# A change to a kernel

A Trainium2 kernel in raw Bass. Each change is traced through the code before it is run; then its result is given, and at the end why.

## The inputs

From the reference program:

~~~python
D_MODEL = 1024
BATCH = 1
SEQ = 512
DEPTH = 2
CTX_LEN = 256
GRID_W = 64
D_MIX = D_MODEL
CONV_CH = D_MIX // 2
RET_HEADS = 4
RET_DK = (D_MIX - CONV_CH) // RET_HEADS
RET_DV = RET_DK
RET_W = RET_HEADS * RET_DV
N_PROJ = 3 * CONV_CH + 4 * RET_W
CHUNK = 128
ROPE_BASE = 10000.0
PEER_HEADS = 8
N_KEYS = 128
N_EXPERTS = N_KEYS * N_KEYS
PEER_TOPK = 16
PEER_DK = 256
PEER_HALF = PEER_DK // 2
PEER_BLOCK = 128
ALPHA = float((2 * DEPTH) ** 0.25)
BETA = float((8 * DEPTH) ** -0.25)
LN_EPS = 1e-5
GN_EPS = 1e-5
kernel_name = 'hybrid_conv_retention_peer_dit'
_drawn_inputs = setup_inputs
def setup_inputs(seed: int = 0) -> dict:
    key = jax.random.key(seed)
    ks = jax.random.split(key, 17)
    n = jax.random.normal
    f32 = jnp.float32
    col_scale = jnp.concatenate([
        jnp.ones((2 * CONV_CH,), f32), jnp.full((CONV_CH,), BETA, f32),
        jnp.ones((2 * RET_W,), f32), jnp.full((RET_W,), BETA, f32),
        jnp.ones((RET_W,), f32)])
    return {
        'x': n(ks[0], (BATCH, SEQ, D_MODEL), f32),
        'c': n(ks[1], (BATCH, D_MODEL), f32),
        'ctx': n(ks[2], (BATCH, CTX_LEN, D_MODEL), f32),
        'c_ctx': n(ks[3], (D_MODEL,), f32),
        'w_mod': n(ks[4], (DEPTH, D_MODEL, 6 * D_MODEL), f32) * D_MODEL ** -0.5,
        'b_mod': 0.02 * n(ks[5], (DEPTH, 6 * D_MODEL), f32),
        'w_in': n(ks[6], (DEPTH, D_MODEL, N_PROJ), f32) * (D_MODEL ** -0.5) * col_scale,
        'conv_w': n(ks[7], (DEPTH, CONV_CH, 3), f32) * 3 ** -0.5,
        'w_out': n(ks[8], (DEPTH, D_MIX, D_MODEL), f32) * (D_MIX ** -0.5) * BETA,
        'ln1_g': 1.0 + 0.02 * n(ks[9], (DEPTH, D_MODEL), f32),
        'ln1_b': 0.02 * n(ks[10], (DEPTH, D_MODEL), f32),
        'peer_wq': n(ks[11], (DEPTH, D_MODEL, PEER_HEADS * PEER_DK), f32) * D_MODEL ** -0.5,
        'peer_keys': n(ks[12], (DEPTH, 2, N_KEYS, PEER_HALF), f32) * PEER_HALF ** -0.5,
        'peer_u': n(ks[13], (DEPTH, N_EXPERTS, D_MODEL), f32) * D_MODEL ** -0.5,
        'peer_v': n(ks[14], (DEPTH, N_EXPERTS, D_MODEL), f32) * BETA,
        'ln2_g': 1.0 + 0.02 * n(ks[15], (DEPTH, D_MODEL), f32),
        'ln2_b': 0.02 * n(ks[16], (DEPTH, D_MODEL), f32),
    }
def setup_inputs(seed=0):
    import zlib
    import numpy as np
    out = dict(_drawn_inputs(seed))
    spreads = {}
    factors = {}
    for name, (base, spread) in spreads.items():
        noise = np.random.default_rng([zlib.crc32(name.encode()), seed]).standard_normal(out[name].shape)
        drawn = base * np.exp(spread * noise) if base else spread * noise
        out[name] = jnp.asarray(drawn.astype(out[name].dtype))
    for name, factor in factors.items():
        out[name] = (out[name] * factor).astype(out[name].dtype)
    return out
~~~

## The kernel

This version passes the check below. Parts that the changes do not touch are left out, as marked.

~~~python
from contextlib import ExitStack
import concourse.bass as bass
from concourse import mybir
F32 = mybir.dt.float32
F16 = mybir.dt.float16
U32 = mybir.dt.uint32
ALU = mybir.AluOpType
ACT = mybir.ActivationFunctionType
AX = mybir.AxisListType
P = 128
D = 1024
KC = D // P
SEQ, CTX = 512, 256
LAT_B, CTX_B = SEQ // P, CTX // P
NBLK = LAT_B + CTX_B
TOK = NBLK * P
DEPTH = 2
GRID = 64
CONV = D // 2
CCT = CONV // P
HEADS = 4
NCOL = 7 * CCT
ALPHA = float((2 * DEPTH) ** 0.25)
EPS = 1e-5
# ... lines 25 to 32 stand in the diff
GRP = 4
# ... lines 34 to 36 left out
FIRST = (CCT, 2 * CCT, 0)
S_G = 1024.0
INV = 1.0 / (S_H * S_U)
STRIP1, STRIP2 = SEQ + 384, SEQ + 128
# ... lines 41 to 53 stand in the diff
        def sem(name):
            return ctx.enter_context(nc.semaphore(name))
        layer_sems = []
        def persem(name):
            layer_sems.append(sem(name))
            return layer_sems[-1:] * DEPTH
        x = sb("x", [P, NBLK, D])
        ident = sb("ident", [P, P])
        iota = sb("iota", [P, P])
        perm = sb("perm", [P, P])
        cT = sb("cT", [P, KC, 2])
        sT = sb("sT", [P, KC, 2])
# ... lines 66 to 68 left out
        lng = sb("lng", [P, D])
        lnb = sb("lnb", [P, D])
# ... lines 71 to 76 left out
        MODB = 15104
        arena = sb("arena", [P, ARENA])
        at = [0]
        def take(*shape, dt=F32, where=None):
            n = 1
            for s in shape:
                n *= s
            words = n if dt != F16 else n // 2
            a = at[0] if where is None else where
            assert a + words <= ARENA, (a, words)
            if where is None:
                at[0] = a + words
            v = arena[:, a:a + words]
            if dt != F32:
                v = v.bitcast(dt)
            if len(shape) == 1:
                return v
            names = "abcd"[:len(shape)]
            return v.rearrange(f"p ({' '.join(names)}) -> p {' '.join(names)}",
# ... lines 96 to 104 stand in the diff
        catT = hT
        hh = take(KC, TOK, dt=F16)
        hl = take(KC, TOK, dt=F16)
        v_nat = take(NBLK, CONV)
        g_nat = take(NBLK, CONV)
        big = at[0]
        wv = take(KC, CONV)
# ... lines 112 to 117 stand in the diff
        ropeS = take(SEQ)
        convw = take(CCT, 3)
        split_at = at[0]
        wvh, wvl, wgh, wgl = (take(KC, CONV, dt=F16) for _ in range(4))
        at[0] = split_at
        wrh = [take(KC, P, dt=F16) for _ in range(3)]
        wrl = [take(KC, P, dt=F16) for _ in range(3)]
# ... lines 125 to 127 left out
        y_sb = take(TOK)
        at[0] = rest
        q_raw = take(SEQ)
        k_raw = take(SEQ)
# ... lines 132 to 141 stand in the diff
        sv = take(NBLK, PH, 2, TOPK)
        si = take(NBLK, PH, 2, TOPK)
        after_s = at[0]
        wq = [take(KC, P) for _ in range(2)]
# ... lines 146 to 154 left out
        at[0] = 0
# ... lines 156 to 169 left out
        at[0] = after_s
        routeT = take(4, P, dt=F16)
        at[0] += P
        hot_at = at[0]
# ... lines 174 to 177 left out
        after_oh = at[0]
        at[0] = 0
        facc = take(NBLK, D)
        at[0] = after_h
# ... lines 182 to 188 stand in the diff
        assert at[0] == after_hot
        vsh = take(GRP, D, dt=F16)
        vsl = take(GRP, D, dt=F16)
        actb = [actb0, take(TOK)]
# ... lines 193 to 200 left out
        ps = [ctx.enter_context(nc.psum_tensor(f"ps{i}", [P, 512], F32)) for i in range(8)]
# ... lines 202 to 206 left out
        out_done = sem("out_done")
        dve_chain = sem("dve_chain")
# ... lines 209 to 219 stand in the diff
        tr_mm = [persem(f"tr_mm{k}_") for k in range(2)]
        tr_dve = [persem(f"tr_dve{k}_") for k in range(2)]
        tr_act = [persem(f"tr_act{k}_") for k in range(2)]
# ... lines 223 to 227 left out
        wrl_ok = persem("wrl_ok")
# ... lines 229 to 238 left out
        strip_in = persem("strip_in")
        qk_mm = persem("qk_mm")
        qk_ev = persem("qk_ev")
        rot_mm = persem("rot_mm")
        rope_ok = persem("rope_ok")
        sc_mm = persem("sc_mm")
        p_ok = persem("p_ok")
# ... lines 246 to 248 left out
        ret_ok = persem("ret_ok")
        retT_mm = persem("retT_mm")
        head_ok = persem("head_ok")
# ... lines 252 to 254 left out
        lnx_ok = [persem(f"lnx_ok{k}_") for k in range(2)]
# ... lines 256 to 294 left out
        v_mm = persem("v_mm")
# ... lines 296 to 301 stand in the diff
            def link(self, ins):
                self.n += 1
                ins.then_inc(self.s, 1)
                self.eng.wait_ge(self.s, self.n)
            def clear(self):
                if self.n:
                    self.eng.sem_clear(self.s)
                    self.n = 0
        class Stages:
            def __init__(self, eng):
                self.eng, self.n = eng, 0
            def end(self):
# ... lines 314 to 319 stand in the diff
        def new_layer(sp):
            nums = sorted(s.num for s in layer_sems)
# ... lines 322 to 329 stand in the diff
            stages = Stages(sp)
            def mod_load(run, n, s):
                sp.wait_ge(mod_ok[0], n + (NMG * run + 1))
# ... lines 333 to 340 stand in the diff
                if l == 0:
# ... lines 342 to 350 stand in the diff
                    sp.dma_start(modt[0:NMOD, r, :], t["mod"][l, r].rearrange("(a b) -> a b", b=P)).then_inc(modt_in[l], 16)
                for r in range(2 if l == 0 else 1):
                    gate_row(l, r, 2, rows_in)
                sp.dma_start(lng[:, :], t["ln"][l, 0:1, :].to_broadcast([P, D])).then_inc(rows_in[l], 16)
                sp.dma_start(lnb[:, :], t["ln"][l, 1:2, :].to_broadcast([P, D])).then_inc(rows_in[l], 16)
            def w_tile(dst, l, tile, s):
                sp.dma_start(dst, t["w_in"][l, ds(tile)].rearrange("g p a b -> (g p) a b")).then_inc(s, 16)
# ... lines 358 to 406 left out
            def experts(l):
                NB = blocks_of(l)
                def load_u(n, s):
                    sp.wait_ge(ul_ok[l], n + 1)
                    sp.dma_start(uraw[s], t["peer_u"][l, ds(n)].rearrange("g p a b -> (g p) a b")).then_inc(u_in[s][l], 16)
                def load_v(n, s):
                    sp.wait_ge(vl_ok[l], n + 1)
                    sp.dma_start(vraw[s], t["peer_v"][l, ds(n)].rearrange("g p a -> (g p) a")).then_inc(v_in[s][l], 16)
                def group(g, more, mod):
# ... lines 416 to 423 stand in the diff
                        if more or e < GRP - 1:
                            load_v(n + 1, (e + 1) % 2)
                        if more or e < GRP - 2:
# ... lines 427 to 436 left out
                sp.dma_start(lng[:, :], t["ln"][l, 2:3, :].to_broadcast([P, D])).then_inc(rows2_in[l], 16)
# ... lines 438 to 444 stand in the diff
                pass
# ... lines 446 to 452 stand in the diff
        @block.tensor
        def _(pe):
            stages = Stages(pe)
            def mm(out, lhsT, rhs, start, stop):
                return pe.matmul(out, lhsT, rhs, start=start, stop=stop)
            def mm3(out, a, b, start, stop):
                mm(out, a[0], b[0], start, False)
# ... lines 460 to 477 stand in the diff
                last.then_inc(modt_mm[l], 1)
# ... lines 479 to 492 left out
            def mixer(l):
# ... lines 494 to 508 left out
                with pe.Fori(0, CCT) as i:
                    pe.wait_ge(conv_ok[l], i + 1)
                    for r in range(3):
                        pe.wait_ge(wrl_ok[l], i * 3 + (r + 1))
                        for z, (c0, w) in enumerate(TC[:1 if NB == LAT_B else 2]):
                            for k in range(KC):
                                last = mm3(ps[2 * r + z][:, 0:w], (wrh[r][:, k, :], wrl[r][:, k, :]),
# ... lines 516 to 546 stand in the diff
                    if NB > LAT_B:
                        for b in range(CTX_B):
# ... lines 549 to 558 stand in the diff
                for b in range(NB + 1):
# ... lines 560 to 591 left out
                def turn(b, k):
                    pe.wait_ge(route_ok[l], b + (k + 1))
                    for j in range(3):
                        last = pe.transpose(ps[0][:, j * P:(j + 1) * P], route[:, j, :], ident[:, :])
                    last.then_inc(routeT_mm[l], 1)
# ... lines 597 to 613 left out
            def experts(l):
                NB = blocks_of(l)
                outs = [(b, half) for b in range(NB) for half in range(2)]
# ... lines 617 to 625 stand in the diff
                        pe.wait_ge(ul_ok[l], n + 3)
                        pe.wait_ge(gelu_ok[l], n + 1)
                        for z, (c0, w) in enumerate(spans_of(l)):
# ... lines 629 to 634 left out
                    for r in range(0, len(outs), 4):
                        for es in (range(GRP - 1), (GRP - 1,)):
                            for j in range(4):
                                b, half = outs[r + j]
                                if r == 0 and j == 0:
# ... lines 640 to 642 left out
# ... lines 643 to 649 stand in the diff
                                    wh, wl = wth[:, e, b * P:(b + 1) * P], wtl[:, e, b * P:(b + 1) * P]
                                    vh, vl = (v[:, e, half * 512:(half + 1) * 512] for v in (vsh, vsl))
                                    mm(ps[4 + j][:, :], wh, vh, e == 0, False)
# ... lines 653 to 656 left out
                for lo, hi, mod in group_runs(l, NGRP):
                    with pe.Fori(lo, hi) as g:
                        group(g, mod)
# ... lines 660 to 666 stand in the diff
        def _(act):
            stages = Stages(act)
# ... lines 669 to 686 stand in the diff
# ... lines 687 to 705 left out
            def w_split(l, r, landed):
                act.wait_ge(wr_in[r][l], landed)
                copy(wrh[r], wring[r], S_U).then_inc(wrh_ok[l], 1)
            def mixer(l):
# ... lines 710 to 722 left out
                def channels(i, slots):
# ... lines 724 to 729 left out
                    for r in range(slots):
                        act.wait_ge(conv_mm[l], i * 3 + (r + 1))
                        w_split(l, r, i * 16 + 32)
                with act.Fori(0, CCT - 1) as i:
# ... lines 734 to 759 stand in the diff
            def normalize(l, k, b):
                act.wait_ge(lnrs_ok[k][l], b + 1)
                act.activation(x[:, b, :], x[:, b, :], ACT.Identity, bias=nm[:, b:b + 1], scale=rs[:, b:b + 1]).then_inc(lnx_ok[k][l], 1)
# ... lines 763 to 771 left out
            def queries(l):
# ... lines 773 to 776 left out
                def head(i, more):
                    for s in range(2):
                        act.wait_ge(q_mm[l], i * 2 + (s + 1))
                        for z, (c0, w) in enumerate(spans_of(l)):
                            last = copy(qs[s][:, c0:c0 + w], ps[2 * s + z][:, 0:w], INV)
                        last.then_inc(q_ev[l], 1)
                        if more:
                            act.wait_ge(wq_in[s][l], i * 16 + 32)
                            copy(wqh[s], wq[s], S_U).then_inc(wqh_ok[l], 1)
# ... lines 786 to 794 left out
                def turned(b, k):
                    act.wait_ge(routeT_mm[l], b + (k + 1))
                    copy(routeT[:, 0:2, :].rearrange("p a b -> p (a b)"), ps[0][:, 0:2 * P])
                    copy(routeT[:, 2, :], ps[0][:, 2 * P:3 * P], S_G).then_inc(routeT_ok[l], 1)
# ... lines 799 to 817 left out
            def experts(l):
                T = blocks_of(l) * P
                act.sem_inc(gelu_ok[l], 2)
                act.sem_inc(u_mm[l], 1)
                act.sem_inc(v_mm[l], 1)
                def group(g, more, mod):
                    for e in range(GRP):
# ... lines 825 to 830 left out
# ... lines 831 to 838 stand in the diff
                        last.then_inc(gelu_ok[l], 1)
                        act.wait_ge(wf_ok[l], n + (GRP + 1))
                        copy(wth[:, e, 0:T], wf[s][:, 0:T], S_W).then_inc(wh_ok[l], 1)
                def u_split(n, s, landed):
                    act.wait_ge(u_in[s][l], landed)
                    act.wait_ge(u_mm[l], n)
                    copy(ush[s], uraw[s], S_U).then_inc(uh_ok[l], 1)
                act.wait_ge(u_in[0][l], 16)
                copy(ush[0], uraw[0], S_U).then_inc(uh_ok[l], 1)
# ... lines 848 to 854 left out
# ... lines 855 to 861 stand in the diff
        def _(pool):
            stages = Stages(pool)
            own = Own(pool, pool_chain)
            def nothing(l):
                pass
# ... lines 867 to 873 stand in the diff
                    pool.tensor_tensor(xb, xb, lnb[:, :], ALU.add).then_inc((x_ok, x2_ok)[k][l], 1)
# ... lines 875 to 878 left out
            def routing(l):
# ... lines 880 to 886 left out
                def gated(b):
                    pool.wait_ge(glo_ok[l], b + 1)
                    pool.sem_inc(pool_held, 1)
                    with pool.Fori(0, P // (2 * QT)) as i:
                        for h in range(2):
                            pool.wait_ge(hot_ok[l], b * (P // QT) + i * 2 + (h + 1))
                            pool.tensor_tensor(oh1l[h], oh1[h], routeT[:, 3, ds(i * (2 * QT) + h * QT, QT)][:, None, :].to_broadcast([P, NKEY, QT]), ALU.mult).then_inc(hotg_ok[l], 1)
# ... lines 894 to 898 left out
# ... lines 899 to 905 stand in the diff
        def _(dve):
            stages = Stages(dve)
            own = Own(dve, dve_chain)
            link = own.link
            def hold():
                dve.sem_inc(dve_held, 1)
            def tt(out, a, b, op):
# ... lines 913 to 928 stand in the diff
                link(last)
                dve.tensor_scalar(modc[:, KC:2 * KC, :], modc[:, KC:2 * KC, :], 1.0, None, ALU.add)
                dve.tensor_scalar(modc[:, 4 * KC:5 * KC, :], modc[:, 4 * KC:5 * KC, :], 1.0, None, ALU.add).then_inc(modc_ok[l], 1)
# ... lines 932 to 949 left out
            def w_split(l, r, n):
                dve.wait_ge(wrh_ok[l], n)
                low(wrl[r], wring[r], wrh[r], S_U).then_inc(wrl_ok[l], 1)
# ... lines 953 to 960 left out
            def mixer(l):
# ... lines 962 to 969 left out
                def channels(i, slots):
# ... lines 971 to 988 left out
                    if slots == 3:
                        w_split(l, 2, i * 3 + 6)
                        dve.wait_ge(wrl_ok[l], i * 3 + 6)
                    else:
                        dve.wait_ge(conv_ok[l], i + 2)
                    hold()
                    own.clear()
                with dve.Fori(0, CCT - 1) as i:
# ... lines 997 to 1015 stand in the diff
                        elif n < NBLK:
                            a = P - P * (n - LAT_B)
                            tt(Psc[:, n, :], ps[6 + n % 2][:, :], strip2[:, a:a + SEQ], ALU.mult).then_inc(p_ok[l], 1)
# ... lines 1019 to 1024 stand in the diff
                    link(last)
                    for b in range(NB):
                        last = dve.bn_aggr(mv[:, b, :], gst[:, b, :])
# ... lines 1028 to 1041 stand in the diff
                dve.bn_aggr(mv[:, b, :], st[:, :, :]).then_inc(lnvar_ok[k][l], 1)
# ... lines 1043 to 1047 left out
            def split_block(b, high_done, n, low_done):
                dve.wait_ge(high_done, n)
                c = slice(b * P, (b + 1) * P)
                low(hl[:, :, c], hT[:, :, c], hh[:, :, c], S_H).then_inc(low_done, 1)
# ... lines 1052 to 1077 left out
                def head(i, more):
                    if more:
                        for s in range(2):
                            q_split(s, i * 2 + (s + 3))
                    for s in range(2):
                        dve.wait_ge(s_mm[l], i * 2 + (s + 1))
                        svj, sij = svj2[s], sij2[s]
                        hold()
                        sc = [ps[4 + 2 * s + b // 4][:, (b % 4) * P:(b % 4 + 1) * P] for b in range(NB)]
                        for b in range(NB):
                            last = dve.max(svj[:, b, 0:8], sc[b])
                        link(last)
                        for b in range(NB):
                            dve.max_index(sij[:, b, 0:8], svj[:, b, 0:8], sc[b])
                        for b in range(NB):
                            last = dve.match_replace(left[:, b, :], svj[:, b, 0:8], sc[b], NEG)
                        link(last)
                        for b in range(NB):
                            last = dve.max(svj[:, b, 8:16], left[:, b, :])
                        link(last)
                        for b in range(NB):
                            last = dve.max_index(sij[:, b, 8:16], svj[:, b, 8:16], left[:, b, :])
                        link(last)
                        dve.tensor_copy(sv[:, 0:NB, ds(i), s, :].rearrange("p b a t -> p b (a t)"), svj[:, 0:NB, :])
                        dve.tensor_copy(si[:, 0:NB, ds(i), s, :].rearrange("p b a t -> p b (a t)"), sij[:, 0:NB, :]).then_inc(topk_ok[l], 1)
                    dve.wait_ge(topk_ok[l], i * 2 + 4)
                    hold()
                    own.clear()
# ... lines 1106 to 1108 left out
            def routing(l):
# ... lines 1110 to 1207 left out
                one_hot_ranks(NB - 2, 1)
# ... lines 1209 to 1214 stand in the diff
                stats(l, 1, b)
            def experts(l):
# ... lines 1217 to 1221 left out
                dve.sem_inc(ul_ok[l], 2)
                dve.sem_inc(vl_ok[l], 2)
                dve.sem_inc(wf_ok[l], GRP)
                dve.sem_inc(f_ok[l], 4)
# ... lines 1226 to 1228 left out
                    dve.scalar_tensor_tensor(usl[s], uraw[s], S_U, ush[s], ALU.mult, ALU.subtract).then_inc(ul_ok[l], 1)
# ... lines 1230 to 1237 stand in the diff
                            u_split(n + 1, (e + 1) % 2)
# ... lines 1239 to 1244 left out
                        tt(w3, a3, graw[:, e, 0:NB, :], ALU.mult).then_inc(wf_ok[l], 1)
                        dve.wait_ge(wh_ok[l], n + 1)
                        dve.scalar_tensor_tensor(wtl[:, e, 0:T], wf[s][:, 0:T], S_W, wth[:, e, 0:T], ALU.mult, ALU.subtract).then_inc(wl_ok[l], 1)
                    for j, (b, half) in enumerate(outs):
                        dve.wait_ge(v_mm[l], g * len(outs) + (j + 2))
                        f = facc[:, b, half * 512:(half + 1) * 512]
                        tt(f, f, ps[4 + j % 4][:, :], ALU.add).then_inc(f_ok[l], 1)
                        if not more and j % 4 == 3:
# ... lines 1253 to 1255 left out
                            for m in (b - 1, b):
# ... lines 1257 to 1264 stand in the diff
                    with dve.Fori(lo, hi) as g:
                        group(g, True, mod)
                group(NGRP - 1, False, False)
# ... lines 1268 to 1274 stand in the diff
    import numpy as np
    a = {k: np.asarray(v) for k, v in inputs.items()}
    L = DEPTH
# ... lines 1278 to 1297 left out
    where = np.arange(SEQ)
    ang = np.where(d[:, None] < P // 2, where // GRID, where % GRID) * 10000.0 ** (-(d[:, None] % nf) / nf)
    out["ropeC"], out["ropeS"] = np.cos(ang), np.sin(ang)
    perm = np.zeros((P, P))
# ... lines 1302 to 1311 left out
    out["strip1"] = np.where(u >= 0, np.exp(np.abs(u) * lf), np.exp(np.abs(u) * lb)) * P ** -0.5
# ... lines 1313 to 1327 stand in the diff
~~~

## The check

Each version is built for the chip and then run in the instruction-level simulator with its race detector on. The run must end, and the outputs must be finite and agree with the reference within bounds. A version can fail by a data race, a semaphore race, a deadlock, NaN or inf, wrong values, a read of memory that it has not written, or a refusal by the build. The simulator fills memory that was never written with NaN and refuses most reads of bytes that still belong to an earlier tile. The race detector takes semaphore waits and drains, with what follows from them, as order. Queue order serves between TensorE's matmuls and transposes, except in the row-tile case below; on another engine it does not order a compute instruction's write after an earlier compute instruction's read, whatever the distance. It also counts as data races, when nothing orders them, two engines on one PSUM bank and 32-partition quadrant, reads included; two matmuls from different row tiles of one tiling mode into one bank and quadrant; and two Pool instructions in which different Q7 cores both read or both write the same 16 partitions, the cores being counted from each operand's start partition. A wait on an engine's compute instruction covers its earlier compute instructions. Most reads of SBUF or PSUM bytes last written under another tensor's name are refused, padding included.

## Change 1, to the kernel above

~~~diff
--- before.py
+++ after.py
@@ -25,8 +25,9 @@
 NKEY = 128
 PH, TOPK = 8, 16
 NMOD = 6 * KC
-MODW = 512
+MODW = 256
 NMG = NMOD * P // MODW
+MS = 4
 NEG = -3.0e38
 RECTS = [(0, 1, 16, 0), (1, 3, 8, 16), (4, 4, 4, 40), (8, 8, 1, 56)]
 NCAND = 64
@@ -41,13 +42,13 @@
 def blocks_of(layer):
     return NBLK if layer < DEPTH - 1 else LAT_B
 def group_runs(layer, end):
-    n = NMG // 2 if layer < DEPTH - 1 else 0
+    n = NMG // MS if layer < DEPTH - 1 else 0
     return [(0, n, True)] * (n > 0) + [(n, end, False)]
 def nscore(layer):
     return NBLK + (CTX_B if blocks_of(layer) > LAT_B else 0)
 def spans_of(layer):
     return [(0, 384), (384, 384)] if layer < DEPTH - 1 else [(0, 512)]
-def build(nc, t):
+def build(nc, t, upto=None, dbg=()):
     with ExitStack() as ctx:
         def sb(name, shape, dt=F32):
             return ctx.enter_context(nc.sbuf_tensor(name, shape, dt))
@@ -96,9 +97,9 @@
                                **{n_: s for n_, s in zip(names, shape)})
         MODAT = 32384
         at[0] = MODAT
-        wmod = [take(KC, MODW) for _ in range(2)]
-        bmodr = [take(MODW), take(MODW, where=MODB)]
-        modr = [take(MODW) for _ in range(2)]
+        wmod = [take(KC, MODW) for _ in range(MS)]
+        bmodr = [take(MODW) if s >= 2 else take(MODW, where=MODB + s * MODW) for s in range(MS)]
+        modr = [take(MODW) for _ in range(MS)]
         modt = take(2, P, where=0)
         at[0] = 0
         hT = take(KC, TOK)
@@ -112,6 +113,7 @@
         wg = take(KC, CONV)
         w_out = take(KC, D, where=big)
         wring = [take(KC, P) for _ in range(3)]
+        slot3_at = at[0] - KC * P
         strip1 = take(STRIP1)
         strip2 = take(STRIP2)
         ropeC = take(SEQ)
@@ -132,10 +134,9 @@
         qT = take(TOK)
         kT = take(TOK)
         Psc = take(NBLK, SEQ)
-        Pctx = q_raw.rearrange("p (a b) -> p a b", a=CTX_B)
         gst = take(NBLK, 6)
-        onrm = Psc.rearrange("p a b -> p (a b)")[:, 0:NBLK * P].rearrange("p (a b) -> p a b", a=NBLK)
-        retn = Psc.rearrange("p a b -> p (a b)")[:, NBLK * P:2 * NBLK * P].rearrange("p (a b) -> p a b", a=NBLK)
+        Pctx = take(CTX_B, CTX, where=split_at + KC * P)
+        onrm = take(NBLK, P, where=slot3_at)
         tmp = take(D, where=rest)
         h2T = hT
         at[0] = after_h = 2 * KC * TOK
@@ -182,7 +183,7 @@
         ush = [take(KC, P, dt=F16) for _ in range(2)]
         usl = [take(KC, P, dt=F16) for _ in range(2)]
         actb0 = take(TOK)
-        assert at[0] == MODB and MODB + MODW <= hot_at
+        assert at[0] == MODB and MODB + 2 * MODW <= hot_at
         at[0] = hot_at
         uraw = [take(KC, P) for _ in range(2)]
         vraw = [take(D) for _ in range(2)]
@@ -209,11 +210,11 @@
         pool_chain = sem("pool_chain")
         dve_held = sem("dve_held")
         pool_held = sem("pool_held")
-        wmod_in = [persem(f"wmod_in{s}_") for s in range(2)]
+        wmod_in = [persem(f"wmod_in{s}_") for s in range(MS)]
         rows_in = persem("rows_in")
         mod_mm = persem("mod_mm")
         mod_ok = persem("mod_ok")
-        modr_out = [persem(f"modr_out{s}_") for s in range(2)]
+        modr_out = [persem(f"modr_out{s}_") for s in range(MS)]
         modt_in = persem("modt_in")
         modt_mm = persem("modt_mm")
         modc_ok = persem("modc_ok")
@@ -296,6 +297,7 @@
         f_ok = persem("f_ok")
         rows2_in = persem("rows2_in")
         x2_ok = persem("x2_ok")
+        x2odd_ok = persem("x2odd_ok")
         class Own:
             def __init__(self, eng, s):
                 self.eng, self.s, self.n = eng, s, 0
@@ -314,6 +316,7 @@
                 self.n += 1
                 self.eng.drain().then_inc(stage_done, 1)
                 self.eng.wait_ge(stage_done, 5 * self.n)
+                return self.n == upto
             def begin(self):
                 self.end()
                 self.eng.drain()
@@ -322,8 +325,17 @@
             runs = [i for i in range(len(nums)) if not i or nums[i] != nums[i - 1] + 1] + [len(nums)]
             for a, b in zip(runs, runs[1:]):
                 sp.sem_clear(range(nums[a], nums[b - 1] + 1))
+        def dump(sp):
+            o = 0
+            for v in dbg:
+                v = eval(v, scope)
+                n = v.free_size()
+                sp.dma_start(t["dbg"][:, o:o + n], v.rearrange("p (a b) -> p a b", a=1) if 0 else v).then_inc(out_done, 16)
+                o += n
+            sp.wait_ge(out_done, 16 * len(dbg))
         def ds(i, n=1):
             return bass.ds(i, n)
+        scope = dict(globals(), **locals())
         block = ctx.enter_context(nc.Block())
         @block.sync
         def _(sp):
@@ -333,8 +345,8 @@
                 sp.dma_start(wmod[s], t["w_mod"][run, ds(n)].rearrange("g p a b -> (g p) a b")).then_inc(wmod_in[s][0], 16)
                 sp.dma_start(bmodr[s][0:2, :], t["b_mod"][run, ds(n)].to_broadcast([2, MODW])).then_inc(wmod_in[s][0], 16)
             def mod_stored(run):
-                for s in range(2):
-                    sp.wait_ge(modr_out[s][0], 16 * (NMG // 2 * (run + 1) + 1))
+                for s in range(MS):
+                    sp.wait_ge(modr_out[s][0], 16 * (NMG // MS * (run + 1) + 1))
             def gate_row(l, r, which, s):
                 sp.dma_start(gate[:, r, :], t["mod"][l, r:r + 1, which * D:(which + 1) * D].to_broadcast([P, D])).then_inc(s[l], 16)
             def modulation(l):
@@ -342,9 +354,9 @@
                     for dst, src in ((ident, "ident"), (iota, "iota"), (perm, "perm")):
                         sp.dma_start(dst[:, :], t[src]).then_inc(consts_in, 16)
                     sp.dma_start(cT[:, :, :], t["c2"]).then_inc(consts_in, 16)
-                    with sp.Fori(0, NMG // 2) as i:
-                        for s in range(2):
-                            mod_load(0, i * 2 + s, s)
+                    with sp.Fori(0, NMG // MS) as i:
+                        for s in range(MS):
+                            mod_load(0, i * MS + s, s)
                     sp.dma_start(x[:, :, :], t["x"].rearrange("(b p) d -> p b d", p=P)).then_inc(x_in, 16)
                     mod_stored(0)
                 for r in range(2):
@@ -416,8 +428,8 @@
                     for e in range(GRP):
                         n = g * GRP + e
                         if mod and e == 0:
-                            for s in range(2):
-                                mod_load(l + 1, g * 2 + s, s)
+                            for s in range(MS):
+                                mod_load(l + 1, g * MS + s, s)
                         sp.wait_ge(wf_ok[l], n + 1)
                         sp.dma_start(graw[:, e, 0:NB, :],
                                      t["gates"][0:NB, :, ds(n), :].rearrange("b p i t -> p (b i) t")).then_inc(g_in[e][l], 16)
@@ -438,7 +450,7 @@
                 sp.dma_start(lnb[:, :], t["ln"][l, 3:4, :].to_broadcast([P, D])).then_inc(rows2_in[l], 16)
                 if l == DEPTH - 1:
                     for b in range(LAT_B):
-                        sp.wait_ge(x2_ok[l], b + 1)
+                        sp.wait_ge((x2odd_ok if b % 2 else x2_ok)[l], b // 2 + 1)
                         sp.dma_start(t["out"][b * P:(b + 1) * P, :], x[:, b, :]).then_inc(out_done, 16)
                     sp.wait_ge(out_done, 16 * LAT_B)
             def nothing(l):
@@ -446,7 +458,9 @@
             for l in range(DEPTH):
                 for stage in (modulation, columns, mixer, project, queries, routing, experts):
                     stage(l)
-                    stages.end()
+                    if stages.end():
+                        dump(sp)
+                        return
                 if l < DEPTH - 1:
                     new_layer(sp)
                     stages.begin()
@@ -460,18 +474,18 @@
                 mm(out, a[0], b[1], False, False)
                 return mm(out, a[1], b[0], False, stop)
             def mod_rows(run, n, s):
-                pe.wait_ge(wmod_in[s][0], n * 16 + (32 - 16 * s + 16 * NMG * run))
+                pe.wait_ge(wmod_in[s][0], n * (32 // MS) + (32 - 32 // MS * (s - NMG * run)))
                 for k in range(KC):
-                    last = mm(ps[4 + s][0:2, :], sT[:, k, :], wmod[s][:, k, :], k == 0, k == KC - 1)
+                    last = mm(ps[4 + s][0:2, 0:MODW], sT[:, k, :], wmod[s][:, k, :], k == 0, k == KC - 1)
                 last.then_inc(mod_mm[0], 1)
             def modulation(l):
                 if l == 0:
                     pe.wait_ge(consts_in, 64)
                     pe.wait_ge(silu_ok, 1)
-                    with pe.Fori(0, NMG // 2) as i:
-                        for s in range(2):
-                            pe.wait_ge(mod_ok[0], i * 2 + (s + 1))
-                            mod_rows(0, i * 2 + s, s)
+                    with pe.Fori(0, NMG // MS) as i:
+                        for s in range(MS):
+                            pe.wait_ge(mod_ok[0], i * MS + (s + 1))
+                            mod_rows(0, i * MS + s, s)
                 pe.wait_ge(modt_in[l], 32)
                 for r in range(2):
                     last = pe.transpose(ps[0][:, r * NMOD:(r + 1) * NMOD], modt[0:NMOD, r, :], ident[0:NMOD, 0:NMOD])
@@ -516,31 +530,35 @@
                                            (hh[:, k, c0:c0 + w], hl[:, k, c0:c0 + w]), k == 0, k == KC - 1)
                         last.then_inc(conv_mm[l], 1)
                 pe.wait_ge(conv_ok[l], CCT + 1)
-                with pe.Fori(0, HEADS) as i:
-                    pe.wait_ge(head_ok[l], i + 1)
+                def qk(i, k):
                     for r in range(2):
-                        pe.wait_ge(wrl_ok[l], i * 2 + (3 * CCT + r + 1))
+                        pe.wait_ge(wrl_ok[l], i * 2 + (3 * CCT + 2 * k + r + 1))
                         for z, (c0, w) in enumerate(TC):
                             if z and r == 0 and NB == LAT_B:
                                 continue
-                            for k in range(KC):
-                                last = mm3(ps[2 * r + z][:, 0:w], (wrh[r][:, k, :], wrl[r][:, k, :]),
-                                           (hh[:, k, c0:c0 + w], hl[:, k, c0:c0 + w]), k == 0, k == KC - 1)
+                            for c in range(KC):
+                                last = mm3(ps[2 * r + z][:, 0:w], (wrh[r][:, c, :], wrl[r][:, c, :]),
+                                           (hh[:, c, c0:c0 + w], hl[:, c, c0:c0 + w]), c == 0, c == KC - 1)
                         last.then_inc(qk_mm[l], 1)
+                def rotate(i, k):
                     for r, raw in enumerate((q_raw, k_raw)):
-                        pe.wait_ge(qk_ev[l], i * 2 + (r + 1))
-                        mm(ps[4 + r][:, :], perm[:, :], raw, True, True).then_inc(rot_mm[l], 1)
-                    pe.wait_ge(rope_ok[l], i * 2 + 2)
-                    NS = nscore(l)
+                        if not r and k:
+                            pe.wait_ge(p_ok[l], i * NS + k * NS)
+                        pe.wait_ge(qk_ev[l], i * 2 + (2 * k + r + 1))
+                        mm(ps[6 + r][:, :], perm[:, :], raw, True, True).then_inc(rot_mm[l], 1)
+                def scores(i, k):
+                    pe.wait_ge(rope_ok[l], i * 2 + (2 * k + 2))
                     for n in range(NS):
                         if n >= 2:
-                            pe.wait_ge(p_ok[l], i * NS + (n - 1))
+                            pe.wait_ge(p_ok[l], i * NS + (k * NS + n - 1))
                         if n < NBLK:
                             mm(ps[6 + n % 2][:, :], kT[:, n * P:(n + 1) * P], qT[:, 0:SEQ], True, True).then_inc(sc_mm[l], 1)
                         else:
                             s = n - NBLK + LAT_B
                             mm(ps[6 + n % 2][:, 0:CTX], kT[:, s * P:(s + 1) * P], qT[:, SEQ:TOK], True, True).then_inc(sc_mm[l], 1)
+                def values(i):
                     pe.wait_ge(p_ok[l], i * NS + NS)
+                    pe.wait_ge(head_ok[l], i + 1)
                     for b in range(LAT_B):
                         for s in range(NBLK):
                             last = mm(ps[4][:, b * P:(b + 1) * P], Psc[:, s, b * P:(b + 1) * P], v_nat[:, s, ds(i * P, P)], s == 0, s == NBLK - 1)
@@ -549,10 +567,28 @@
                             for s in range(CTX_B):
                                 last = mm(ps[5][:, b * P:(b + 1) * P], Pctx[:, s, b * P:(b + 1) * P], v_nat[:, LAT_B + s, ds(i * P, P)], s == 0, s == CTX_B - 1)
                     last.then_inc(o_mm[l], 1)
+                def turn(i):
                     pe.wait_ge(ret_ok[l], i + 1)
                     for b in range(NB):
-                        last = pe.transpose(ps[b // 4][:, (b % 4) * P:(b % 4 + 1) * P], retn[:, b, :], ident[:, :])
+                        last = pe.transpose(ps[4 + b // 4][:, (b % 4) * P:(b % 4 + 1) * P], onrm[:, b, :], ident[:, :])
                     last.then_inc(retT_mm[l], 1)
+                NS = nscore(l)
+                qk(0, 0)
+                rotate(0, 0)
+                scores(0, 0)
+                qk(0, 1)
+                rotate(0, 1)
+                with pe.Fori(0, HEADS - 2) as i:
+                    values(i)
+                    scores(i, 1)
+                    qk(i, 2)
+                    turn(i)
+                    rotate(i, 2)
+                values(HEADS - 2)
+                scores(HEADS - 2, 1)
+                turn(HEADS - 2)
+                values(HEADS - 1)
+                turn(HEADS - 1)
             def project(l):
                 NB = blocks_of(l)
                 pe.wait_ge(wout_in[l], 16)
@@ -617,9 +653,9 @@
                 def group(g, mod):
                     for e in range(GRP):
                         if mod and e == 2:
-                            for s in range(2):
+                            for s in range(MS):
                                 pe.wait_ge(f_ok[l], g * len(outs) + (s + 1))
-                                mod_rows(l + 1, g * 2 + s, s)
+                                mod_rows(l + 1, g * MS + s, s)
                         n = g * GRP + e
                         s = e % 2
                         pe.wait_ge(uh_ok[l], n + 1)
@@ -643,7 +679,7 @@
                                     pe.wait_ge(vh_ok[l], m + 1)
                                     pe.wait_ge(vl_ok[l], m + 3)
                                 if mod and r == 0 and j == 0 and es != (GRP - 1,):
-                                    pe.wait_ge(mod_ok[0], g * 2 + (2 + NMG * (l + 1) + 2))
+                                    pe.wait_ge(mod_ok[0], g * MS + (NMG * (l + 1) + 2 * MS))
                                 if es != (GRP - 1,):
                                     pe.wait_ge(f_ok[l], g * len(outs) + (r + j + 1))
                                 for e in es:
@@ -660,7 +696,8 @@
             for l in range(DEPTH):
                 for stage in (modulation, columns, mixer, project, queries, routing, experts):
                     stage(l)
-                    stages.end()
+                    if stages.end():
+                        return
                 if l < DEPTH - 1:
                     stages.begin()
         @block.scalar
@@ -669,18 +706,18 @@
             def copy(out, in_, scale=1.0):
                 return act.activation(out, in_, ACT.Copy, scale=scale)
             def mod_store(run, n, s):
-                act.wait_ge(mod_ok[0], n + (NMG * run + 3))
+                act.wait_ge(mod_ok[0], n + (NMG * run + MS + 1))
                 act.dma_start(t["mod"][run, :, ds(n * MODW, MODW)], modr[s][0:2, :]).then_inc(modr_out[s][0], 16)
             def modulation(l):
                 if l == 0:
-                    act.sem_inc(modr_out[0][0], 16)
-                    act.sem_inc(modr_out[1][0], 16)
+                    for s in range(MS):
+                        act.sem_inc(modr_out[s][0], 16)
                     act.wait_ge(consts_in, 64)
                     act.activation(sT[:, :, :], cT[:, :, :], ACT.Silu).then_inc(silu_ok, 1)
                     act.wait_ge(eps_ok, 1)
-                    with act.Fori(0, NMG // 2) as i:
-                        for s in range(2):
-                            mod_store(0, i * 2 + s, s)
+                    with act.Fori(0, NMG // MS) as i:
+                        for s in range(MS):
+                            mod_store(0, i * MS + s, s)
             def to_columns(l, k, b):
                 r = b // LAT_B
                 n = 2 * b + 1
@@ -734,26 +771,36 @@
                     channels(i, 3)
                 channels(CCT - 1, 2)
                 act.wait_ge(conv_ok[l], CCT + 1)
-                def head(i, more):
+                def qk(i, k):
                     for r, (raw, dst) in enumerate(((q_raw, qT), (k_raw, kT))):
-                        act.wait_ge(qk_mm[l], i * 2 + (r + 1))
+                        act.wait_ge(qk_mm[l], i * 2 + (2 * k + r + 1))
                         last = copy(raw, ps[2 * r][:, :], INV)
                         if r or NB > LAT_B:
                             last = copy(dst[:, SEQ:TOK], ps[2 * r + 1][:, 0:CTX], INV)
                         last.then_inc(qk_ev[l], 1)
-                    if more:
-                        for r in range(2):
-                            w_split(l, r, i * 16 + 16 * (CCT + 2))
+                def splits(i, k):
+                    for r in range(2):
+                        w_split(l, r, i * 16 + 16 * (CCT + k + 1))
+                def spread(i):
                     act.wait_ge(var_ok[l], i + 1)
                     act.activation(sd[:, 0:NB], mv[:, 0:NB, 1], ACT.Sqrt, bias=eps[:, :]).then_inc(sd_ok[l], 1)
-                    act.wait_ge(retT_mm[l], i + 1)
-                    last = copy(catT[:, ds(i + CCT), 0:SEQ].rearrange("p a b -> p (a b)"), ps[0][:, :])
+                def turned(i):
+                    act.wait_ge(retT_mm[l], i + 2)
+                    last = copy(catT[:, ds(i + CCT), 0:SEQ].rearrange("p a b -> p (a b)"), ps[4][:, :])
                     if NB > LAT_B:
-                        last = copy(catT[:, ds(i + CCT), SEQ:TOK].rearrange("p a b -> p (a b)"), ps[1][:, 0:CTX])
+                        last = copy(catT[:, ds(i + CCT), SEQ:TOK].rearrange("p a b -> p (a b)"), ps[5][:, 0:CTX])
                     last.then_inc(head_ok[l], 1)
-                with act.Fori(0, HEADS - 1) as i:
-                    head(i, True)
-                head(HEADS - 1, False)
+                qk(0, 0)
+                splits(0, 1)
+                qk(0, 1)
+                with act.Fori(0, HEADS - 2) as i:
+                    splits(i, 2)
+                    spread(i)
+                    qk(i, 2)
+                    turned(i)
+                for i in range(HEADS - 2, HEADS):
+                    spread(i)
+                    turned(i)
             def deviation(l, k, b):
                 act.wait_ge(lnvar_ok[k][l], b + 1)
                 act.activation(sd[:, b:b + 1], mv[:, b, 1:2], ACT.Sqrt, bias=eps[:, :]).then_inc(lnsd_ok[k][l], 1)
@@ -831,8 +878,8 @@
                         act.wait_ge(v_in[s][l], g * (8 * GRP) + 16 * (e // 2 + 1))
                         copy(vsh[:, e, :], vraw[s], S_V).then_inc(vh_ok[l], 1)
                         if mod and e == 3:
-                            for k in range(2):
-                                mod_store(l + 1, g * 2 + k, k)
+                            for k in range(MS):
+                                mod_store(l + 1, g * MS + k, k)
                         act.wait_ge(u_mm[l], n + 2)
                         for z, (c0, w) in enumerate(spans_of(l)):
                             last = act.activation(actb[s][:, c0:c0 + w], ps[2 * s + z][:, 0:w], ACT.Gelu, scale=1.0 / (S_H * S_U))
@@ -855,7 +902,8 @@
             for l in range(DEPTH):
                 for stage in (modulation, columns, mixer, project, queries, routing, experts):
                     stage(l)
-                    stages.end()
+                    if stages.end():
+                        return
                 if l < DEPTH - 1:
                     stages.begin()
         @block.gpsimd
@@ -867,7 +915,7 @@
             def affine(l, k, rows):
                 NB = blocks_of(l)
                 pool.wait_ge(rows[l], 64 if NB > LAT_B else 48)
-                for b in range(NB):
+                for b in range(0, NB, 1 if k == 0 else 2):
                     xb = x[:, b, :]
                     pool.wait_ge(lnx_ok[k][l], b + 1)
                     own.link(pool.tensor_tensor(xb, xb, lng[:, :], ALU.mult))
@@ -899,7 +947,8 @@
             for l in range(DEPTH):
                 for stage in (nothing, nothing, nothing, project, nothing, routing, experts):
                     stage(l)
-                    stages.end()
+                    if stages.end():
+                        return
                 if l < DEPTH - 1:
                     stages.begin()
         @block.vector
@@ -913,16 +962,16 @@
                 return dve.tensor_tensor(out, a, b, op)
             def mod_rows(run, n, s):
                 dve.wait_ge(mod_mm[0], n + (NMG * run + 1))
-                dve.wait_ge(modr_out[s][0], n * 8 + (16 - 8 * s + 8 * NMG * run))
-                tt(modr[s][0:2, :], ps[4 + s][0:2, :], bmodr[s][0:2, :], ALU.add).then_inc(mod_ok[0], 1)
+                dve.wait_ge(modr_out[s][0], n * (16 // MS) + (16 - 16 // MS * (s - NMG * run)))
+                tt(modr[s][0:2, :], ps[4 + s][0:2, 0:MODW], bmodr[s][0:2, :], ALU.add).then_inc(mod_ok[0], 1)
             def modulation(l):
                 if l == 0:
                     dve.memset(eps[:, :], EPS).then_inc(eps_ok, 1)
-                    dve.sem_inc(mod_ok[0], 2)
+                    dve.sem_inc(mod_ok[0], MS)
                     dve.wait_ge(consts_in, 64)
-                    with dve.Fori(0, NMG // 2) as i:
-                        for s in range(2):
-                            mod_rows(0, i * 2 + s, s)
+                    with dve.Fori(0, NMG // MS) as i:
+                        for s in range(MS):
+                            mod_rows(0, i * MS + s, s)
                 dve.wait_ge(modt_mm[l], 1)
                 for r in range(2):
                     last = dve.tensor_copy(modc[:, :, r], ps[0][:, r * NMOD:(r + 1) * NMOD])
@@ -997,19 +1046,20 @@
                     channels(i, 3)
                 channels(CCT - 1, 2)
                 NS = nscore(l)
-                def head(i, more):
+                def rope(i, k):
                     for r, (raw, dst) in enumerate(((q_raw, qT), (k_raw, kT))):
-                        dve.wait_ge(rot_mm[l], i * 2 + (r + 1))
+                        dve.wait_ge(rot_mm[l], i * 2 + (2 * k + r + 1))
                         link(tt(dst[:, 0:SEQ], raw, ropeC, ALU.mult))
-                        link(tt(raw, ps[4 + r][:, :], ropeS, ALU.mult))
+                        link(tt(raw, ps[6 + r][:, :], ropeS, ALU.mult))
                         tt(dst[:, 0:SEQ], dst[:, 0:SEQ], raw, ALU.add).then_inc(rope_ok[l], 1)
-                    dve.wait_ge(rope_ok[l], i * 2 + 2)
-                    if more:
-                        for r in range(2):
-                            w_split(l, r, i * 2 + (3 * CCT + r + 3))
-                    dve.wait_ge(strip_in[l], i * 32 + 32)
+                    dve.wait_ge(rope_ok[l], i * 2 + (2 * k + 2))
+                def splits(i, k):
+                    for r in range(2):
+                        w_split(l, r, i * 2 + (3 * CCT + 2 * k + r + 1))
+                def decays(i, k):
+                    dve.wait_ge(strip_in[l], i * 32 + (32 * k + 32))
                     for n in range(NS):
-                        dve.wait_ge(sc_mm[l], i * NS + (n + 1))
+                        dve.wait_ge(sc_mm[l], i * NS + (NS * k + n + 1))
                         if n < LAT_B:
                             a = 384 - P * n
                             tt(Psc[:, n, :], ps[6 + n % 2][:, :], strip1[:, a:a + SEQ], ALU.mult).then_inc(p_ok[l], 1)
@@ -1019,6 +1069,7 @@
                         else:
                             a = 384 - P * (n - NBLK)
                             tt(Pctx[:, n - NBLK, :], ps[6 + n % 2][:, 0:CTX], strip1[:, a:a + CTX], ALU.mult).then_inc(p_ok[l], 1)
+                def normal(i):
                     dve.wait_ge(o_mm[l], i + 1)
                     for b in range(NB):
                         last = dve.bn_stats(gst[:, b, :], ps[4 + b // 4][:, (b % 4) * P:(b % 4 + 1) * P])
@@ -1028,14 +1079,30 @@
                     last.then_inc(var_ok[l], 1)
                     dve.wait_ge(sd_ok[l], i + 1)
                     link(dve.reciprocal(rs[:, 0:NB], sd[:, 0:NB]))
+                    dve.wait_ge(retT_mm[l], i + 1)
                     for b in range(NB):
                         last = dve.tensor_scalar(onrm[:, b, :], ps[4 + b // 4][:, (b % 4) * P:(b % 4 + 1) * P], mv[:, b, 0:1], rs[:, b:b + 1], ALU.subtract, ALU.mult)
                     link(last)
-                    tt(retn[:, 0:NB, :], onrm[:, 0:NB, :], g_nat[:, 0:NB, ds(i * P, P)], ALU.mult).then_inc(ret_ok[l], 1)
+                    tt(onrm[:, 0:NB, :], onrm[:, 0:NB, :], g_nat[:, 0:NB, ds(i * P, P)], ALU.mult).then_inc(ret_ok[l], 1)
+                    dve.wait_ge(ret_ok[l], i + 1)
+                dve.sem_inc(retT_mm[l], 1)
+                rope(0, 0)
+                splits(0, 1)
+                decays(0, 0)
+                rope(0, 1)
+                hold()
+                own.clear()
+                with dve.Fori(0, HEADS - 2) as i:
+                    splits(i, 2)
+                    decays(i, 1)
+                    normal(i)
+                    rope(i, 2)
+                    hold()
                     own.clear()
-                with dve.Fori(0, HEADS - 1) as i:
-                    head(i, True)
-                head(HEADS - 1, False)
+                decays(HEADS - 2, 1)
+                normal(HEADS - 2)
+                normal(HEADS - 1)
+                own.clear()
             def stats(l, k, b):
                 dve.bn_stats(st[:, 0, :], x[:, b, 0:512])
                 link(dve.bn_stats(st[:, 1, :], x[:, b, 512:D]))
@@ -1209,6 +1276,11 @@
                 indices(NB - 2, 1)
                 new_chain()
                 matrices(NB - 1)
+            def affine2(l, b):
+                xb = x[:, b, :]
+                dve.wait_ge(lnx_ok[1][l], b + 1)
+                link(tt(xb, xb, lng[:, :], ALU.mult))
+                tt(xb, xb, lnb[:, :], ALU.add).then_inc(x2odd_ok[l], 1)
             def norm2(l, b):
                 link(dve.scalar_tensor_tensor(ftmp, facc[:, b, :], 1.0 / (S_W * S_V), gate[:, b // LAT_B, :], ALU.mult, ALU.mult))
                 link(dve.scalar_tensor_tensor(x[:, b, :], x[:, b, :], ALPHA, ftmp, ALU.mult, ALU.add))
@@ -1230,8 +1302,8 @@
                 def group(g, more, mod):
                     for e in range(GRP):
                         if mod and e == 2:
-                            for s in range(2):
-                                mod_rows(l + 1, g * 2 + s, s)
+                            for s in range(MS):
+                                mod_rows(l + 1, g * MS + s, s)
                         s = e % 2
                         n = g * GRP + e
                         if e < GRP - 1 or more:
@@ -1257,8 +1329,11 @@
                                 norm2(l, m)
                                 if m:
                                     factors(l, 1, m - 1)
+                                if m > 1 and m % 2 == 0:
+                                    affine2(l, m - 1)
                     if not more:
                         factors(l, 1, NB - 1)
+                        affine2(l, NB - 1)
                     dve.wait_ge(f_ok[l], g * len(outs) + (len(outs) + 4))
                 u_split(0, 0)
                 for lo, hi, mod in group_runs(l, NGRP - 1):
@@ -1268,7 +1343,8 @@
             for l in range(DEPTH):
                 for stage in (modulation, columns, mixer, project, queries, routing, experts):
                     stage(l)
-                    stages.end()
+                    if stages.end():
+                        return
                 if l < DEPTH - 1:
                     stages.begin()
 def layouts(inputs):
@@ -1313,15 +1389,20 @@
     u = (np.arange(STRIP2)[None, :] - P - d[:, None])[None]
     out["strip2"] = (np.exp((u + CTX) * lf) + np.exp((SEQ - u) * lb)) * P ** -0.5
     return {k: np.ascontiguousarray(v, np.float32) for k, v in out.items()}
-def kernel(**inputs):
+def program(arrays, upto=None, dbg=()):
     import concourse.bacc as bacc
-    from concourse.bass_utils import run_bass_kernel_spmd
-    arrays = layouts(inputs)
     nc = bacc.Bacc("TRN2", target_bir_lowering=False, num_devices=1)
     t = {k: nc.dram_tensor(f"in_{k}", v.shape, F32, kind="ExternalInput").ap() for k, v in arrays.items()}
     t["gates"] = nc.dram_tensor("gates", [NBLK, P, NKEY, P], F32, kind="Internal").ap()
     t["mod"] = nc.dram_tensor("mod", [DEPTH, 2, 6 * D], F32, kind="Internal").ap()
     t["out"] = nc.dram_tensor("out", [SEQ, D], F32, kind="ExternalOutput").ap()
-    build(nc, t)
+    if upto is not None:
+        t["dbg"] = nc.dram_tensor("dbg", [P, 60000], F32, kind="ExternalOutput").ap()
+    build(nc, t, upto, dbg)
+    return nc
+def kernel(**inputs):
+    from concourse.bass_utils import run_bass_kernel_spmd
+    arrays = layouts(inputs)
+    nc = program(arrays)
     r = run_bass_kernel_spmd(nc, [{f"in_{k}": v for k, v in arrays.items()}], core_ids=[0])
     return r.results[0]["out"].reshape(1, SEQ, D)
~~~

### Trace

1. Hunks, in order.
- Constants: `MODW = 256`, so `NMG` = 6144/256 = 24; `MS = 4` slots; `group_runs` gives 6 modulation groups.
- Buffers `wmod`, `bmodr`, `modr`: four half-width slots. `Pctx` moves to `split_at + KC*P`, `onrm` to `slot3_at`; `retn` goes.
- Semaphores: `wmod_in` and `modr_out` become four each; `x2odd_ok` is new.
- `upto`, `dbg`, `dump`, `scope`: debugging path.
- Modulation on all queues: counts in terms of `MS`; PSUM banks 4 to 7.
- Retention heads: split into `qk`, `rotate`, `scores`, `values`, `turn` and software-pipelined; rotation moves to banks 6 and 7, transposes to 4 and 5.
- Second normalization: Pool takes even blocks, Vector odd ones through `affine2`.

2. Space. `wmod` was 2·8·512 = 8192 words and is 4·8·256 = 8192. `bmodr` in the region from `MODAT` on is 2·256 = 512, as before; `modr` is 1024, as before. Slots 0 and 1 of `bmodr` sit at MODB and MODB+256, so the assert `MODB + 2 * MODW <= hot_at` bounds the same 512 words. No growth.

3. Modulation counts, with n = 4g+s.
- `wmod_in[s]` wait: 8(4g+s) + 32 − 8s + 192·run = 32(g+1) + 192·run. Six loads of 32 per run give 192.
- `modr_out[s]` wait: 4(4g+s) + 16 − 4s + 96·run = 16(g+1) + 96·run, against the initial 16 and six stores of 16.
- `mod_store` waits `n + 24·run + 5`: four seeds plus tile n itself.
- `mod_load` waits n+1+24·run, meaning tile n−4 was added; that covers the matmul's read of `wmod[s]` and the read of `bmodr[s]`.
- `mod_stored(0)`: 16·(6+1) = 112 = 16 + 96.

All agree, first trip to last.

4. Do banks 4 to 7 collide with the expert sums? For layer 0 `outs` has 12 entries and `f_ok` starts at 4. The last reader of bank 4+s in group g−1 is output 8+s, whose increment brings 4+12(g−1)+8+s+1 = 12g+s+1. That is exactly `g * len(outs) + (s + 1)`. In the other direction the value matmuls wait `mod_ok` ≥ 4g+24+8; the real value after this group's four adds is 4+24+4(g+1) = 4g+32. Both directions are ordered; `u` products stay in banks 0 to 3.

5. Is there a cycle among the queues there? At e = 2, Tensor waits only for the previous group's `f_ok` and loaded weights; Vector adds at e = 2; Scalar stores at e = 3. SP's load at group g, e = 0 needs `mod_ok` 4g+s+25; at g = 0 the value is already 28, and later the previous group supplied it. No cycle.

6. Aliasing of `Pctx`. The `wrh` tiles are 512 words each, so `split_at + 1024` is `wrh[2]`, exactly 512 words. Its last reader is the last convolution's matmuls and split. `decays` writes `Pctx` after `sc_mm`, incremented by a later TensorE instruction, so the convolution's reads are finished. Head splits use r = 0 and 1 only.

7. Aliasing of `onrm`. 768 words lie inside `wring[2]`'s 1024. `channels(CCT - 1, 2)` splits only two slots for the heads. The last split reads of slot 2 precede `wrl_ok`, awaited by TensorE before the last convolution, and `onrm` is written after `o_mm`. SP's load lines are left out; on the printed lines nobody consumes a third slot for heads.

8. Head counts, h = i+k. `wrl_ok` 12+2h+r+1, `qk_ev` 2h+r+1, `rope_ok` 2h+2, `sc_mm` NS·h+n+1, `strip_in` 32h+32, `wr_in` 16(CCT+h+1). With k = 1 the last one equals the old prefetch value for head i+1. Loop i = 0, 1 makes heads 2 and 3; the tail does `scores(2, 1)` and two `values`. All four heads occur once per queue.

9. `Psc` is overwritten for head i+1 while head i is summed? TensorE runs `values(i)` before `scores(i, 1)`; `decays(i, 1)` waits `sc_mm` of the latter, which covers `values(i)`. Old `onrm` and `retn` no longer live in `Psc`, so `normal(i)` after `decays(i, 1)` does not clobber it.

10. `q_raw`, `k_raw`, `qT`, `kT`. Scalar's `qk(i, 2)` writes them after `qk_mm`. TensorE's `qk(i, 2)` follows `scores(i, 1)` and waits `wrl_ok`, which Vector raises in `splits(i, 2)` after `rope` of head i+1 and its `rope_ok` wait. Thus scores, rotation and rope reads are all done. For head 1, `splits(0, 1)` follows `rope(0, 0)` likewise.

11. Banks in the heads.
- 0 to 3: TensorE's `qk` waits `wrl_ok`, behind `wrh_ok` from Scalar's `splits`, queued after Scalar's reads of the previous head.
- 6 and 7: `rotate` waits `p_ok` = h·NS, so every decay read is over; `scores` waits `rope_ok`, so rope's reads are over.
- 4 and 5: `turn` waits `ret_ok`, after Vector's reads; Scalar's `turned` raises `head_ok`, which `values(i+1)` awaits as i+2. The initial `head_ok` increment is in left-out code, but the old first head waited the same value 1.

12. Could `retT_mm`, now raised by two engines, be met ambiguously? Vector adds 1 first. Its wait at i = 0 asks 1; TensorE's first increment needs `ret_ok`, which comes after that wait. Scalar asks i+2, needing the seed and i+1 transposes. The same wait protects `onrm` from being overwritten under a transpose. Unambiguous.

13. Deadlock, middle trip i = 1. Vector: splits(3), decays(2), normal(1), rope(3). TensorE: values(1), scores(2), qk(3), turn(1), rotate(3). Scalar: splits(3), spread(1), qk(3), turned(1). `values(1)` needs `head_ok` 2 from `turned(0)`; `normal(1)` needs `spread(1)`; `rotate(3)` needs Scalar's `qk(3)`, queued before `turned(1)`. It progresses. Tail: decays(3), normal(2), normal(3) match. Vector's chain is cleared each trip, so constant waits hold; the final clear follows a `ret_ok` wait.

14. Vector same-engine hazards. `gst`, `mv`, `rs` are rewritten after the `sd_ok` wait or a `link`; the in-place product on `onrm` follows `link(last)`, and `ret_ok` is awaited before the next use.

15. `affine2`. Blocks: m = 2 gives 1, m = 4 gives 3, the end gives NB−1 (5 or 3). Pool takes 0, 2, 4. SP waits b//2+1 on the matching semaphore: 1, 1, 2, 2. Block m−1 is waited for only after `norm2(m)` and `factors(m-1)`, so Scalar has what it needs even if it takes one deviation ahead. Reads of `lng` and `lnb` need `rows2_in`; Vector's wait is not printed. `norm2` reads `gate`, apparently loaded on the same semaphore (Pool waits 64 or 48), and the Trainium skill says only a full count tells that shared DMAs landed. That is probable closure, not printed.

16. Debugging code: `upto` is None, so `end()` returns False and `dump` never runs.

17. No fault is found on the printed lines. The riskiest new access is `affine2`'s read of `lng`/`lnb`; next is `onrm` over `wring[2]`, closed by `dve.wait_ge(o_mm[l], i + 1)`. The remaining doubt is the left-out Vector wait on `rows2_in` and SP's head loads. The forecast is a pass.

Verdict before the run: it passes the check (chance of passing: 83 in 100).

### Result

The version passed the check.

## Why change 1 passed

A near version was refused by the build:

~~~text
AssertionError: matmul output free dimension mismatch: expected 256 (rhs free dimension), but got 512
  line 698, in _: stage(l)
  line 488, in modulation: mod_rows(0, i * MS + s, s)
  line 479, in mod_rows: last = mm(ps[4 + s][0:2, :], sT[:, k, :], wmod[s][:, k, :], k == 0, k == KC - 1)
  line 471, in mm: return pe.matmul(out, lhsT, rhs, start=start, stop=stop)
~~~

From that version to this one:

~~~diff
--- before.py
+++ after.py
@@ -477,5 +477,5 @@
                 pe.wait_ge(wmod_in[s][0], n * (32 // MS) + (32 - 32 // MS * (s - NMG * run)))
                 for k in range(KC):
-                    last = mm(ps[4 + s][0:2, :], sT[:, k, :], wmod[s][:, k, :], k == 0, k == KC - 1)
+                    last = mm(ps[4 + s][0:2, 0:MODW], sT[:, k, :], wmod[s][:, k, :], k == 0, k == KC - 1)
                 last.then_inc(mod_mm[0], 1)
             def modulation(l):
@@ -964,5 +964,5 @@
                 dve.wait_ge(mod_mm[0], n + (NMG * run + 1))
                 dve.wait_ge(modr_out[s][0], n * (16 // MS) + (16 - 16 // MS * (s - NMG * run)))
-                tt(modr[s][0:2, :], ps[4 + s][0:2, :], bmodr[s][0:2, :], ALU.add).then_inc(mod_ok[0], 1)
+                tt(modr[s][0:2, :], ps[4 + s][0:2, 0:MODW], bmodr[s][0:2, :], ALU.add).then_inc(mod_ok[0], 1)
             def modulation(l):
                 if l == 0:
~~~

Halving the slot width is where this change broke in the near version. With `MODW = 256`, `wmod[s]` is `take(KC, MODW)`, so `wmod[s][:, k, :]` is 256 columns wide, while each PSUM tensor is declared `[P, 512]`. A full slice `ps[4 + s][0:2, :]` is therefore 512 wide. The rule is the message's: the matmul output's free dimension must equal that of the rhs, "expected 256 (rhs free dimension), but got 512".

The passing line writes `ps[4 + s][0:2, 0:MODW]`. The add needs the same slice, because `modr[s][0:2, :]` and `bmodr[s][0:2, :]` are also 256 wide; the near version left it full there too, but the build stopped at the matmul, so a refusal at the add is likely and not run. In the old kernel `MODW = 512` made the full slice match, which is what protected the line.

The rest holds by its counts. Each slot waits 32(g+1) + 192·run for loads and 16(g+1) + 96·run for stores. In the heads, `scores(i, 1)` follows `values(i)` on TensorE, so `decays(i, 1)`, behind `sc_mm`, overwrites `Psc` only after it was summed. `head_ok` keeps banks 4 and 5 from reuse before Scalar has copied them.

On a chip. No chip run of this version is shown, and a pass in the simulator leaves that open.

The trace in hindsight. Steps 3 to 13 carry the pass: the slot counts, the reuse of banks 4 to 7 and the pipelined head order all recount correctly. None of them compares the operand widths in `mod_rows`, so the risk that the near version shows was left unexamined; step 2 counted only the storage.

Step 1 is false in "Modulation on all queues": Pool's first stage is `nothing`.

Steps 7, 11 and 15 leaned on left-out lines: SP's head loads, the initial `head_ok` increment, and Vector's wait for `lng` and `lnb`. The pass shows that the checker met no fault there for this program; it does not print those lines.

To carry over. When a tile-width constant shrinks below a PSUM tensor's declared width, compare the free size of every matmul output and elementwise operand that still takes a full slice with the operands that shrank.
